# A change to a kernel

A Trainium2 kernel in raw Bass for eight cores. Each change is traced through the code before it is run; then its result is given, and at the end why.

## The inputs

From the reference program:

~~~python
D_MODEL = 1024
BATCH = 1
SEQ = 1024
DEPTH = 1
N_POOL_GROUPS = 4
POOL_WINDOWS = (2, 4, 8, 16)
D_POOL = D_MODEL // 2
POOL_GROUP_DIM = D_POOL // N_POOL_GROUPS
HEAD_DIM = 64
D_ATTN = D_MODEL - D_POOL
N_HEADS = D_ATTN // HEAD_DIM
D_MIX = D_POOL + D_ATTN
D_IN = D_POOL + 3 * D_ATTN
D_FF = ((8 * D_MODEL // 3 + 255) // 256) * 256
CONV_WIDTH = 3
Q_BLOCK = 128
N_MOD = 6
EPS = 1e-6
kernel_name = "hybrid_pool_stickbreaking_convffn_adaln"
_drawn_inputs = setup_inputs
def setup_inputs(seed: int = 0) -> dict:
    key = jax.random.key(seed)
    ks = jax.random.split(key, 20)
    f32 = jnp.float32
    n = lambda k, shape, s: jax.random.normal(k, shape, f32) * s
    return {
        "x": n(ks[0], (BATCH, SEQ, D_MODEL), 1.0),
        "c": n(ks[1], (BATCH, D_MODEL), 1.0),
        "ada_w": n(ks[2], (DEPTH, D_MODEL, N_MOD * D_MODEL), 0.5 * D_MODEL ** -0.5),
        "ada_b": n(ks[3], (DEPTH, N_MOD * D_MODEL), 0.02),
        "norm1_g": 1.0 + n(ks[4], (DEPTH, D_MODEL), 0.05),
        "w_in": n(ks[5], (DEPTH, D_MODEL, D_IN), D_MODEL ** -0.5),
        "pool_w": n(ks[6], (DEPTH, N_POOL_GROUPS, POOL_GROUP_DIM, POOL_GROUP_DIM), POOL_GROUP_DIM ** -0.5),
        "pool_b": n(ks[7], (DEPTH, N_POOL_GROUPS, POOL_GROUP_DIM), 0.02),
        "pool_scale": 1.0 + n(ks[8], (DEPTH, D_POOL), 0.1),
        "q_norm_g": 1.0 + n(ks[9], (DEPTH, HEAD_DIM), 0.05),
        "k_norm_g": 1.0 + n(ks[10], (DEPTH, HEAD_DIM), 0.05),
        "attn_out_g": 1.0 + n(ks[11], (DEPTH, N_HEADS, HEAD_DIM), 0.05),
        "w_out": n(ks[12], (DEPTH, D_MIX, D_MODEL), D_MIX ** -0.5),
        "norm2_g": 1.0 + n(ks[13], (DEPTH, D_MODEL), 0.05),
        "w_up": n(ks[14], (DEPTH, D_MODEL, 2 * D_FF), D_MODEL ** -0.5),
        "conv_w": n(ks[15], (DEPTH, CONV_WIDTH, 2 * D_FF), CONV_WIDTH ** -0.5),
        "conv_b": n(ks[16], (DEPTH, 2 * D_FF), 0.02),
        "w_down": n(ks[17], (DEPTH, D_FF, D_MODEL), D_FF ** -0.5),
    }
def setup_inputs(seed=0):
    import zlib
    import numpy as np
    out = dict(_drawn_inputs(seed))
    spreads = {}
    factors = {'norm1_g': 3.821,
     'pool_b': 8.0,
     'pool_scale': 3.098,
     'q_norm_g': 8.0,
     'k_norm_g': 8.0,
     'attn_out_g': 5.294,
     'norm2_g': 3.852,
     'conv_b': 8.0}
    for name, (base, spread) in spreads.items():
        noise = np.random.default_rng([zlib.crc32(name.encode()), seed]).standard_normal(out[name].shape)
        drawn = base * np.exp(spread * noise) if base else spread * noise
        out[name] = __import__('jax').numpy.asarray(drawn.astype(out[name].dtype))
    for name, factor in factors.items():
        out[name] = (out[name] * factor).astype(out[name].dtype)
    return out
~~~

## The kernel

This version passes the check below. Parts that the changes do not touch are left out, as marked.

~~~python
from contextlib import ExitStack
import numpy as np
import concourse.bass as bass
from concourse import mybir
F32 = mybir.dt.float32
F32R = mybir.dt.float32r
BF16 = mybir.dt.bfloat16
ALU = mybir.AluOpType
ACT = mybir.ActivationFunctionType
AXIS = mybir.AxisListType
P = 128
CORES = 8
# ... lines 13 to 17 left out
POOL_WINDOWS = (2, 4, 8, 16)
HEADS, HD = 8, 64
PAIRS = HEADS * HD // P
DFF = 2816
FT = DFF // P
NB = S // P
CONV_HALO = 2
HALO = 18
RUN = P // 2
HQ, SEG = RUN + CONV_HALO, RUN + HALO
Q, OWN = 2 * HQ, 2 * SEG
QOFF = HALO - CONV_HALO
EPS = 1e-6
MASKED = -1e30
CH = 1024
HALF = 512
STEPS = NB + 1
# ... lines 35 to 40 stand in the diff
SCALE1, SHIFT1, GATE1, SHIFT2, SCALE2, GATE2 = range(6)
ADA_ORDER = (1, 0, 2, 3, 4, 5)
QUARTERS, GATE2_STEPS = 4, 3
KEYS_FIRST, VALUES_FIRST = (1, 2, 3, 4, 0), 3
EARLY = len(KEYS_FIRST)
X_ORDER = (1, 2, 0, 3, 4, 5, 6, 7)
X_NTH = {b: n + 1 for n, b in enumerate(X_ORDER)}
K_NTH = {b: n + 1 for n, b in enumerate(KEYS_FIRST + (5, 6, 7))}
KBUFS = 5
XBUFS = 5
# ... lines 51 to 57 stand in the diff
SUMS_BESIDE = (19, 20)
SUMS_IN = tuple(tuple(range(a, b)) for a, b in ((21, 22), (22, 24), (24, 26), (26, 28), (28, 31), (31, 34), (34, 37), (37, 38), (38, 40)))
OUT_FIRST = 5
GATE2_IN = {6: 0, 9: 1, 12: 2, 15: 3}
FIRST = (("c", KT), ("ident", P))
HEAD = (("scale1_b", KT), ("n1", KT), ("q_g", 1), ("k_g", 1))
PAR = (("of_a", len(MIXED)), ("of_b", len(MIXED)), ("bias_a", len(MIXED)), ("bias_b", len(MIXED)), ("last_a", FIRST_IN),
       ("goes_on", FIRST_IN), ("valid", 1), ("ada_b", 5 * KT), ("n2", KT), ("pool_b", GROUPS), ("pool_s", GROUPS),
       ("out_g", PAIRS), ("conv_w", 3 * 2 * FT), ("conv_b", 2 * FT))
TAB = (("headavg", P), ("tri", P), ("keep", Q), ("invcnt", GROUPS * Q))
TAB2 = (("masks", MASKED_STEPS * HQ),)
def columns_of(fields):
    cols, end = {}, 0
    for name, n in fields:
        cols[name] = slice(end, end + n)
        end += n
    return cols, end
# ... lines 75 to 77 left out
TAB_COL, TAB_END = columns_of(TAB)
# ... lines 79 to 95 left out
OWN_SLOT = {("xr", 5): 1, ("xr", 6): 0, ("xr", 7): 1, ("ada", 38): 0, ("ada", 39): 1}
RING0 = 5
RING1 = 16
def hybrid_layer(nc, w, cb, head, xb, xr, xo, first, par, tab, tab2, g2b, pw, out):
    with ExitStack() as ctx:
        base = (nc.sbuf_base + 31) // 32 * 32
        top = [base]
        def at(name, shape, dt, off):
            return nc.alloc_sbuf_tensor_at(name, shape, dt, offset=off)
        def take(nbytes):
            off = top[0]
            top[0] = (off + nbytes + 31) // 32 * 32
            assert top[0] <= 229368, top[0]
            return off
        def new(name, shape, dt=F32):
            n = 4 if dt != BF16 else 2
            for d in shape[1:]:
# ... lines 113 to 118 stand in the diff
        mask_b = new("mask_b", [P, MASKED_STEPS, HQ], BF16)
        c_act, c_row, head_sb = new("c_act", [P, KT]), new("c_row", [P, D])[:, :], new("first_params", [P, HEAD_END])
        mod_sum = new("mod_sum", [P, 5 * KT])
        modc = new("modc", [P, 5 * KT])
        gain = new("gain", [P, 2 * KT])
        qk_gain = new("qk_gain", [P, 1])
        x_own = new("x_own", [P, KT, OWN])
        ring = [new(f"ring{j}", [P, CH]) for j in range(RING0)]
        kv_at = take(4 * KT * HALF * 4)
        wk_hi, wk_lo, wv_hi, wv_lo = (at(name, [P, KT, HALF], F32R, kv_at + KT * HALF * 4 * j)
                                      for j, name in enumerate(("wk_hi", "wk_lo", "wv_hi", "wv_lo")))
        ring += [at(f"ring{RING0 + j}", [P, CH], F32, kv_at + 4 * CH * j) for j in range(RING1)]
        x_at = take(2 * XBUFS * KT * P * 4)
        x_buf = lambda name, j, shape, dt, off=0: at(name, shape, dt, x_at + 4 * KT * P * j + off)
        x_hi = [x_buf(f"x_hi{b}", X_HOME[b][0], [P, KT, P], F32R) for b in range(NB)]
        x_lo = [x_buf(f"x_lo{b}", X_HOME[b][1], [P, KT, P], F32R) for b in range(NB)]
        x_raw = [x_buf(f"x_raw{b}", X_HOME[b][1], [P, CH], F32) for b in range(NB)]
        v_rows = [x_buf(f"v_rows{b}", XBUFS + b % 4, [P, HALF], F32, HALF * 4 * (b // 4)) for b in range(NB)]
        h_at = take(4 * KT * OWN)
        h_own, mix = at("h_own", [P, KT, OWN], F32, h_at), at("mix", [P, KT, Q], F32, h_at)
        sq, c_line = at("sq", [P, KT, OWN], F32, h_at), at("c_line", [1, D], F32, h_at)
        win_a = at("win_a", [P, GROUPS, OWN], F32, h_at)
        win_b = at("win_b", [P, GROUPS, OWN], F32, h_at + 4 * GROUPS * OWN)
        xss, rstd_x = new("xss", [P, NB]), new("rstd_x", [P, NB])
        shift_b = new("shift_b", [P, 2 * HALF])
        q_pad = new("q_pad", [P, 2, PAIRS, 2, HQ])
        k_at = take(KBUFS * HALF * 4)
        k_rows = [at(f"k_rows{j}", [P, HALF], F32, k_at + HALF * 4 * j) for j in range(KBUFS)]
        kn_at = take(2 * HALF * 4)
        kn = [at(f"kn{j}", [P, HALF], F32, kn_at + HALF * 4 * j) for j in range(2)]
        ksq = kn
        sq_sum = at("sq_sum", [P, OWN], F32, kn_at)
        kT_at = take(2 * HALF * 4)
        kT = [at(f"kT{j}", [P, HALF], F32, kT_at + HALF * 4 * j) for j in range(2)]
        ksum, krstd = new("ksum", [P, HEADS]), new("krstd", [P, HEADS])
        shift_sum = [at("shift_sum_k", [P, HALF], F32, k_at), at("shift_sum_v", [P, HALF], F32, kT_at + HALF * 4)]
        rstd_own = at("rstd_own", [P, OWN], F32, kT_at + HALF * 4)
        tab2_sb = at("tables2", [P, TAB2_END], F32, kn_at + HALF * 4)
        u_cols = new("u_cols", [P, GROUPS, OWN])
        z_at = take(KT * CH * 4)
# ... lines 159 to 164 stand in the diff
        kT_first = at("kT_first", [P, HALF], F32, z_at + HEADS * HQ * 4 * 12)
        v_first = at("v_first", [P, HALF], F32, z_at + HEADS * HQ * 4 * 13)
        ring += [at(f"w_key{j}", [P, CH], F32, z_at + 4 * CH * j) for j in range(KT // 2)]
        ring += [at(f"w_value{j}", [P, CH], F32, z_at + 4 * CH * (KT // 2 + j)) for j in range(KT // 2)]
        ring += [x_buf(f"w_u{g}", g, [P, CH], F32) for g in range(GROUPS)]
        ring += [at(f"rows{j}", [P, CH], F32, z_at + 4 * HEADS * Q * 4 + 4 * CH * j) for j in range(2)]
        qsq = at("qsq", [P, PAIRS * Q], F32, z_at)
        wpool, gate2_b = x_buf("wpool", 0, [P, GROUPS, P], F32), x_buf("gate2_b", 2, [P, D], F32)
        acc = [x_buf(f"gate2_acc{j}", 3, [P, 2, 256], F32, 2048 * j) for j in range(2)]
        osq = x_buf("osq", XBUFS + 4, [P, PAIRS * Q], F32)
        x2T, h2 = zbuf("x2T", 0), zbuf("h2", 1)
        sq2 = zbuf("sq2", 2)
        x2_rows = at("x2_rows", [P, D], F32, z_at + HEADS * Q * 4 * 3)
        out_rows = at("out_rows", [P, D], F32, z_at + HEADS * Q * 4 * 4)
        rstd2 = at("rstd2", [P, Q], F32, z_at + HEADS * Q * 4 * 5)
        wd_hi = [x_buf(f"wd_hi{n}", j, [P, D], F32R) for n, j in enumerate((0, 1, 4))]
        wd_lo = [x_buf(f"wd_lo{n}", XBUFS + j, [P, D], F32R) for n, j in enumerate((0, 1, 4))]
        ffn_at = z_at + HEADS * Q * 4 * 6
        ffn = lambda name, j, n=2, dt=F32: [at(f"{name}{i}", [P, P], dt, ffn_at + 4 * P * (j + i)) for i in range(n)]
        cgate, cval, silu, ff = ffn("cgate", 0), ffn("cval", 2), ffn("silu", 4), ffn("ff", 6)
        ff_hi, ff_lo = ffn("ff_hi", 8, 1 + DOWN_LAG, F32R), ffn("ff_lo", 9 + DOWN_LAG, 1 + DOWN_LAG, F32R)
        ps = ctx.enter_context(nc.psum_tensor("ps", [P, 8, 512], F32))
        KP, VP, KTB, Z0, O0 = 0, 1, 2, 3, 6
        def c_(name, a=0, b=None):
            t, sl = ((head_sb, HEAD_COL[name]) if name in HEAD_COL else (par_sb, PAR_COL[name]) if name in PAR_COL else
                     (tab_sb, TAB_COL[name]) if name in TAB_COL else (first_sb, FIRST_COL[name]))
# ... lines 191 to 193 left out
        ident, headavg, tri = c_("ident"), c_("headavg"), c_("tri")
        def sem(name):
            return ctx.enter_context(nc.semaphore(name))
        s_cb, s_first = sem("c_line_in"), sem("first_in")
        s_par, s_avg, s_tab, s_tab2 = sem("params_in"), sem("head_average_in"), sem("tables_in"), sem("copied_tables_in")
        s_xo, s_g2b, s_pw, s_out = (sem("x_own_in"), sem("gate2_bias_in"), sem("pool_weights_in"), sem("rows_stored"))
        s_ring = [sem(f"ring_in{j}") for j in range(len(ring))]
        s_fill, s_setup = sem("fills_done"), sem("constants_ready")
# ... lines 202 to 209 left out
        s_ownnorm, s_hown = sem("own_x_normed"), sem("h_own_ready")
        s_xin = [sem(f"x_in{b}") for b in range(NB)]
        s_xhi, s_xlo = sem("x_hi_ready"), sem("x_split")
        s_xsq, s_rstdln, s_rstdx = sem("row_squares_summed"), sem("row_rstd_half"), sem("row_rstd_ready")
        s_wkhi, s_wklo, s_wvhi, s_wvlo = (sem("wk_hi_ready"), sem("wk_split"), sem("wv_hi_ready"), sem("wv_split"))
        s_shk, s_shv = sem("shift_products_k_summed"), sem("shift_products_v_summed")
        s_shps, s_shb = sem("shift_row_in_psum"), sem("shift_row_ready")
        s_qk, s_used = sem("q_products"), sem("u_weights_used")
        s_qsq, s_qms, s_qrstd, s_qpad, s_ucols = (sem("q_squared"), sem("q_mean_squares"), sem("q_rstd"), sem("q_ready"),
                                                  sem("u_ready"))
        s_k, s_v, s_kev, s_vev = sem("k_in_psum"), sem("v_in_psum"), sem("k_rows_ready"), sem("v_rows_ready")
        s_kraw, s_vraw = sem("k_raw_out_of_psum"), sem("v_raw_out_of_psum")
        s_ksq, s_ksum, s_krstd, s_kn = sem("k_squared"), sem("k_square_sums"), sem("k_rstd"), sem("k_normed")
        s_kturn, s_kT = sem("k_turned"), sem("kT_ready")
        s_qmixa, s_qmix = sem("mixed_queries_of_run_a"), sem("mixed_queries_ready")
        s_kfirst, s_vfirst = sem("first_block_keys_added"), sem("first_block_values_added")
# ... lines 226 to 231 stand in the diff
        s_osq, s_oms, s_orstd, s_mixo = sem("o_squared"), sem("o_mean_squares"), sem("o_rstd"), sem("o_mix_ready")
        s_proj, s_x2, s_sq2, s_ms2, s_rstd2, s_h2a, s_h2 = (
            sem("out_proj_in_psum"), sem("x2_ready"), sem("x2_squared"), sem("x2_mean_squares"), sem("x2_rstd"),
            sem("h2_scaled"), sem("h2_ready"))
        s_xturn, s_xrows = sem("x2_turned"), sem("x2_rows_ready")
        s_gate, s_val = sem("gate_in_psum"), sem("val_in_psum")
        s_cbase, s_ctap, s_conv = sem("conv_base_ready"), sem("conv_tap_added"), sem("conv_ready")
        s_silu, s_ff, s_ffhi, s_fflo = sem("silu_ready"), sem("ff_ready"), sem("ff_hi_ready"), sem("ff_lo_ready")
        s_wdhi, s_wdlo, s_down = sem("wd_hi_ready"), sem("wd_split"), sem("down_used")
        s_fin, s_rows = sem("ffn_gated"), [sem(f"out_quarter{j}_ready") for j in range(QUARTERS)]
        s_dchain = sem("vector_chain")
        slot_of, fill_of, prev_in = {}, {}, {}
        kv_end = STREAM.index(("out", OUT_FIRST))
        W_SLOT = RING0 + RING1
        fills, holder, n_ring = [0] * len(ring), {}, 0
        for n, chunk in enumerate(STREAM):
# ... lines 248 to 284 left out
        def uc(g):
            return slice(UC * g, UC * g + UC)
        def zps(t, g):
            return ps[:, Z0 + (NU * t + g) % 3, 0:UC]
# ... lines 289 to 308 left out
        def residual(engine, j):
            cols = quarter(j)
            return engine.tensor_tensor(out_rows[:, cols], out_rows[:, cols], x2_rows[:, cols], ALU.add)
# ... lines 312 to 320 left out
        def _(sp):
# ... lines 322 to 324 left out
            for chunk in STREAM:
# ... lines 326 to 356 left out
                if chunk == ("ada", 13):
                    sp.dma_start(tab_sb[:, 0:2 * P], tab[:, 0:2 * P]).then_inc(s_avg, 16)
# ... lines 359 to 370 left out
        def _(pool):
# ... lines 372 to 380 left out
            def pooling():
                u, a, b = (w[:, :, :].rearrange("p g (r t) -> p g r t", r=2) for w in (u_cols, win_a, win_b))
                pool.wait_ge(s_ucols, 2)
                pool.wait_ge(s_loss, NU * 6)
# ... lines 385 to 388 left out
                chained(g_.tensor_tensor(a[:, :, :, 1:], u[:, :, :, 1:], u[:, :, :, 0:SEG - 1], ALU.add))
                chained(g_.tensor_tensor(b[:, 1:, :, 3:], a[:, 1:, :, 3:], a[:, 1:, :, 1:SEG - 2], ALU.add))
                chained(g_.tensor_tensor(a[:, 2:, :, 7:], b[:, 2:, :, 7:], b[:, 2:, :, 3:SEG - 4], ALU.add))
                chained(g_.tensor_tensor(b[:, 3, :, 15:], a[:, 3, :, 15:], a[:, 3, :, 7:SEG - 8], ALU.add))
                inv = c_("invcnt").rearrange("p (g r t) -> p g r t", g=GROUPS, r=2)
                for win, g0 in ((a, 0), (b, 1)):
                    chained(g_.tensor_tensor(win[:, g0::2, :, QOFF:], win[:, g0::2, :, QOFF:], inv[:, g0::2, :, :], ALU.mult))
                    g_.tensor_tensor(u[:, g0::2, :, QOFF:], win[:, g0::2, :, QOFF:], u[:, g0::2, :, QOFF:],
                                     ALU.subtract).then_inc(s_pooled, 1)
            def gate2_sums(j):
                a, summed = acc[j % 2], GATE2_STEPS * j
                both = flat(a[:, :, :])
                for half in range(2):
# ... lines 402 to 406 left out
                    if half == 0:
                        if j >= 2:
                            pool.wait_ge(s_val, gate2_tile[j - 2] + 1)
                        g_.tensor_tensor(both, two, raw(chunk)[:, 512:1024], ALU.add).then_inc(s_g2sum, 1)
                    else:
                        chained(g_.tensor_tensor(two, two, raw(chunk)[:, 512:1024], ALU.add))
                pool.wait_ge(s_g2sum, summed + 1)
                g_.tensor_tensor(both, both, two, ALU.add).then_inc(s_g2sum, 1)
                pool.wait_ge(s_g2sum, summed + 2)
                g_.tensor_tensor(a[:, 0, :], a[:, 0, :], a[:, 1, :], ALU.add).then_inc(s_g2sum, 1)
# ... lines 417 to 427 left out
        def _(act):
            a_ = nc.scalar
            act.preload_act_table_set("silu_and_others")
            for j, bank in enumerate((KTB, KP)):
                act.wait_ge(s_cps, j + 1)
                a_.activation(c_row[:, HALF * j:HALF * j + HALF], ps[:, bank, :], ACT.Silu).then_inc(s_crow, 1)
            act.preload_act_table_set("natural_log_exp_and_others")
            def wk_high(k):
                act.wait_ge(*arrived(("wk", k // 2)))
                act.wait_ge(s_gain, k + 1)
                a_.activation(wk_hi[:, k, :], half_of("wk", k), ACT.Identity, scale=gain[:, k:k + 1]).then_inc(s_wkhi, 1)
            def wv_high(k):
                act.wait_ge(*arrived(("wv", k // 2)))
                a_.activation(wv_hi[:, k, :], half_of("wv", k), ACT.Identity, scale=gain[:, k:k + 1]).then_inc(s_wvhi, 1)
            def x_high(b):
# ... lines 443 to 446 left out
                a_.activation(hi, src, ACT.Identity).then_inc(s_xhi, 1)
            def own_squares():
                act.wait_ge(s_xo, 16)
                a_.activation(sq[:, :, :], x_own[:, :, :], ACT.Square).then_inc(s_sq, 1)
            def own_rstd():
                act.wait_ge(s_ms, 1)
                a_.activation(rstd_own[:, :], ps[:, KTB, 0:OWN], ACT.Ln, bias=EPS, scale=1.0 / D).then_inc(s_msread, 1)
                act.wait_ge(s_msread, 1)
                a_.activation(rstd_own[:, :], rstd_own[:, :], ACT.Exp, scale=-0.5).then_inc(s_rstd, 1)
            def own_tile(k):
# ... lines 457 to 459 left out
                a_.activation(h_own[:, k, :], h_own[:, k, :], ACT.Identity, scale=gain[:, k:k + 1],
                              bias=modc[:, n:n + 1]).then_inc(s_hown, 1)
            def row_rstd(b):
                act.wait_ge(*arrived(("xr", b)))
                a_.activation(raw(("xr", b)), raw(("xr", b)), ACT.Square, accum_out=xss[:, b:b + 1]).then_inc(s_xsq, 1)
                act.wait_ge(s_xsq, b + 1)
                a_.activation(rstd_x[:, b:b + 1], xss[:, b:b + 1], ACT.Ln, bias=EPS, scale=1.0 / D).then_inc(s_rstdln, 1)
                act.wait_ge(s_rstdln, b + 1)
                a_.activation(rstd_x[:, b:b + 1], rstd_x[:, b:b + 1], ACT.Exp, scale=-0.5).then_inc(s_rstdx, 1)
            def shift_row(half):
                act.wait_ge(s_shps, half + 1)
                a_.activation(shift_b[:, HALF * half:HALF * half + HALF], ps[:, KTB, :], ACT.Identity).then_inc(s_shb, 1)
            def query_squares():
                act.wait_ge(s_qk, KT)
                for bank, n, lo in ((Z0, 3 * Q, 0), (Z0 + 1, Q, 3 * Q)):
                    a_.activation(qsq[:, lo:lo + n], ps[:, bank, 0:n], ACT.Square).then_inc(s_qsq, 1)
            def query_rstd():
                for j, (bank, n, lo) in enumerate(((Z0 + 2, 3 * Q, 0), (KTB, Q, 3 * Q))):
                    act.wait_ge(s_qms, j + 1)
                    a_.activation(qsq[:, lo:lo + n], ps[:, bank, 0:n], ACT.Ln, bias=EPS).then_inc(s_qrstd, 1)
                act.wait_ge(s_qrstd, 2)
                a_.activation(qsq[:, :], qsq[:, :], ACT.Exp, scale=-0.5).then_inc(s_qrstd, 1)
            def pooled_input(j, bank, a, b):
                act.wait_ge(s_used, (3, 4)[j])
                a_.activation(u_cols[:, a:b, :], ps[:, bank, 0:(b - a) * OWN].rearrange("p (g t) -> p g t", t=OWN),
                              ACT.Identity).then_inc(s_ucols, 1)
            def key_raw(b):
                act.wait_ge(s_k, K_NTH[b])
                a_.activation(k_rows[b][:, :], k_ps(b), ACT.Identity).then_inc(s_kraw, 1)
            def value_raw(b):
                act.wait_ge(s_v, b + 1)
                a_.activation(v_rows[b][:, :], v_ps(b), ACT.Identity).then_inc(s_vraw, 1)
            def key_squares(b):
                act.wait_ge(s_kev, b + 1)
                if b == 1:
                    act.wait_ge(s_setup, 4)
                if b >= 2:
                    act.wait_ge(s_kturn, b - 1)
                a_.activation(ksq[b % 2][:, :], k_rows[b % KBUFS][:, :], ACT.Square).then_inc(s_ksq, 1)
            def key_rstd(b):
# ... lines 500 to 502 left out
                a_.activation(krstd[:, :], ksum[:, :], ACT.Ln, bias=EPS, scale=1.0 / HD).then_inc(s_krstd, 1)
                act.wait_ge(s_krstd, 2 * b + 1)
                a_.activation(krstd[:, :], krstd[:, :], ACT.Exp, scale=-0.5).then_inc(s_krstd, 1)
            def key_cols(b):
                act.wait_ge(s_kturn, b + 1)
                if b >= 2:
                    act.wait_ge(s_z, NU * (b - 1))
                    act.wait_ge(s_kfirst, min(b - 1, FIRST_IN))
                a_.activation(kT[b % 2][:, :], ps[:, KTB, :], ACT.Identity).then_inc(s_kT, 1)
            def softlog(t):
                for g in range(NU):
                    act.wait_ge(s_z, NU * t + g + 1)
                    if t:
                        act.wait_ge(s_loss, NU * (t - 1) + g + 1)
                    a_.activation(soft[:, uc(g)], zps(t, g), ACT.Abs).then_inc(s_abs, 1)
                for g in range(NU + 1):
                    if g < NU:
                        act.wait_ge(s_abs, NU * t + g + 1)
                        a_.activation(soft[:, uc(g)], soft[:, uc(g)], ACT.Exp, scale=-1.0).then_inc(s_exp, 1)
                    if g:
                        act.wait_ge(s_exp, NU * t + g)
                        a_.activation(soft[:, uc(g - 1)], soft[:, uc(g - 1)], ACT.Ln, bias=1.0).then_inc(s_ln, 1)
            def weights(t):
                for g in range(NU):
                    act.wait_ge(s_e, NU * t + g + 1)
                    if t:
                        act.wait_ge(s_av, t)
                    for r in runs_of(t):
                        bias = 0.0
                        if t in MIXED:
                            n = MIXED.index(t)
                            bias = c_(("bias_a", "bias_b")[r], n, n + 1)
# ... lines 535 to 540 stand in the diff
                    act.wait_ge(s_e, NU * t + g + 1)
                    scale = c_("goes_on", t, t + 1) if t < FIRST_IN else 1.0
                    a_.activation(later_hi[:, uc(g)], later[:, uc(g)], ACT.Identity, scale=scale).then_inc(s_laterhi, 1)
            x_high(1)
            wk_high(0)
            x_high(2)
            wk_high(1)
            x_high(0)
            wk_high(2)
            x_high(3)
            wk_high(3)
            x_high(4)
            for k in range(4, KT):
                wk_high(k)
            own_squares()
            for k in range(6):
                wv_high(k)
# ... lines 558 to 567 left out
            for b in range(VALUES_FIRST):
                value_raw(b)
            shift_row(0)
            key_squares(0)
            key_rstd(0)
            value_raw(3)
            shift_row(1)
            key_squares(1)
            key_rstd(1)
            query_squares()
            query_rstd()
            key_cols(0)
            pooled_input(0, O0, 0, 3)
            for t in range(STEPS):
                softlog(t)
                if t == 0:
                    x_high(5)
# ... lines 585 to 590 stand in the diff
                    key_squares(t + 2)
                    key_rstd(t + 2)
                if t:
                    weights(t)
                else:
                    pooled_input(1, O0 + 1, 3, 4)
                if t + 1 < STEPS:
                    later_high(t)
                if t in (0, 1):
                    x_high(t + 6)
                if t < 3:
                    row_rstd(t + 5)
            act.wait_ge(s_av, STEPS)
            for j in range(2):
                a_.activation(osq[:, 2 * Q * j:2 * Q * j + 2 * Q], ps[:, O0 + j, 0:2 * Q], ACT.Square).then_inc(s_osq, 1)
            for j in range(2):
                act.wait_ge(s_oms, j + 1)
                sl = osq[:, 2 * Q * j:2 * Q * j + 2 * Q]
                a_.activation(sl, ps[:, Z0 + j, 0:2 * Q], ACT.Ln, bias=EPS).then_inc(s_orstd, 1)
                act.wait_ge(s_orstd, 2 * j + 1)
                a_.activation(sl, sl, ACT.Exp, scale=-0.5).then_inc(s_orstd, 1)
            for m in range(KT):
                act.wait_ge(s_x2, m + 1)
                a_.activation(sq2[:, Q * m:Q * m + Q], x2T[:, Q * m:Q * m + Q], ACT.Square).then_inc(s_sq2, 1)
            act.wait_ge(s_ms2, 1)
            a_.activation(rstd2[:, :], ps[:, Z0 + 2, 0:Q], ACT.Ln, bias=EPS, scale=1.0 / D).then_inc(s_rstd2, 1)
            act.wait_ge(s_rstd2, 1)
            a_.activation(rstd2[:, :], rstd2[:, :], ACT.Exp, scale=-0.5).then_inc(s_rstd2, 1)
            act.preload_act_table_set("silu_and_others")
            act.wait_ge(s_first, 16)
            a_.activation(c_act[:, :], c_("c"), ACT.Silu).then_inc(s_cact, 1)
            for j in range(2):
                act.wait_ge(s_xturn, j + 1)
                a_.activation(x2_rows[:, 512 * j:512 * j + 512], ps[:, O0 + j, :], ACT.Identity).then_inc(s_xrows, 1)
            def conv_base(f, half, src, dst, ready):
# ... lines 626 to 629 left out
                a_.activation(runs(dst[f % 2][:, :]), own_rows(src), ACT.Identity,
                              scale=c_("conv_w", 2 * 2 * FT + j, 2 * 2 * FT + j + 1),
                              bias=c_("conv_b", j, j + 1)).then_inc(s_cbase, 1)
            def ff_high(f):
# ... lines 634 to 636 left out
                a_.activation(ff_hi[f % (DOWN_LAG + 1)][:, :], ff[f % 2][:, :], ACT.Identity).then_inc(s_ffhi, 1)
            for f in range(FT):
# ... lines 639 to 644 left out
                a_.activation(wd_hi[f % (DOWN_LAG + 1)][:, :], raw(("down", f)), ACT.Identity).then_inc(s_wdhi, 1)
                act.wait_ge(s_conv, 2 * f + 1)
                a_.activation(silu[f % 2][:, :], cgate[f % 2][:, :], ACT.Silu).then_inc(s_silu, 1)
# ... lines 648 to 650 left out
        def _(dve):
# ... lines 652 to 657 left out
            def add_bias(which):
                a = KT * which
                return v_.tensor_tensor(modc[:, a:a + KT], mod_sum[:, a:a + KT], c_("ada_b", a, a + KT), ALU.add)
# ... lines 661 to 665 left out
            def gain_of(k):
                dve.wait_ge(s_adasum, k + 1)
                v_.tensor_scalar(gain[:, k:k + 1], mod_sum[:, k:k + 1], modc[:, k:k + 1], c_("n1", k, k + 1), ALU.add,
                                 ALU.mult).then_inc(s_gain, 1)
            def shift_of(k):
# ... lines 671 to 674 left out
                v_.tensor_scalar(modc[:, n:n + 1], mod_sum[:, n:n + 1], c_("ada_b", n, n + 1), None,
                                 ALU.add).then_inc(s_shift, 1)
            def wk_low(k):
                dve.wait_ge(s_wkhi, k + 1)
                v_.scalar_tensor_tensor(out=wk_lo[:, k, :], in0=half_of("wk", k), scalar=gain[:, k:k + 1],
                                        in1=wk_hi[:, k, :].bitcast(F32), op0=ALU.mult,
                                        op1=ALU.subtract).then_inc(s_wklo, 1)
            def wv_low(k):
                dve.wait_ge(s_wvhi, k + 1)
                v_.scalar_tensor_tensor(out=wv_lo[:, k, :], in0=half_of("wv", k), scalar=gain[:, k:k + 1],
                                        in1=wv_hi[:, k, :].bitcast(F32), op0=ALU.mult,
                                        op1=ALU.subtract).then_inc(s_wvlo, 1)
            def x_low(b):
                dve.wait_ge(s_xhi, X_NTH[b])
                src, hi, lo = x_cols(b)
                v_.tensor_tensor(lo, src, hi.bitcast(F32), ALU.subtract).then_inc(s_xlo, 1)
            def shift_product(kind, k):
# ... lines 692 to 696 left out
                else:
                    dve.wait_ge(done, k)
                    ins = v_.scalar_tensor_tensor(out=total[:, :], in0=half_of(kind, k), scalar=modc[:, n:n + 1],
                                                  in1=total[:, :], op0=ALU.mult, op1=ALU.add)
                ins.then_inc(done, 1)
            def normed_rows(dst, src, b, cols):
                return v_.scalar_tensor_tensor(out=dst, in0=src, scalar=rstd_x[:, b:b + 1], in1=shift_b[:, cols],
                                               op0=ALU.mult, op1=ALU.add)
# ... lines 705 to 727 left out
            def key_sums(b):
# ... lines 729 to 731 left out
                v_.tensor_reduce(ksum[:, :], ksq[b % 2][:, :].rearrange("p (h d) -> p h d", d=HD), AXIS.X,
                                 ALU.add).then_inc(s_ksum, 1)
# ... lines 734 to 738 left out
            def losses(t):
                for g in range(NU):
                    dve.wait_ge(s_ln, NU * t + g + 1)
                    if t:
                        dve.wait_ge(s_e, NU * (t - 1) + g + 1)
                    v_.scalar_tensor_tensor(out=loss[:, uc(g)], in0=zps(t, g), scalar=0.0, in1=soft[:, uc(g)],
                                            op0=ALU.max, op1=ALU.add).then_inc(s_loss, 1)
            def later_sums(t):
                for g in range(NU):
                    dve.wait_ge(s_loss, NU * t + g + 1)
                    if t == 0:
                        v_.tensor_copy(later[:, uc(g)], loss[:, uc(g)]).then_inc(s_later, 1)
                        continue
                    dve.wait_ge(s_laterlo, NU * (t - 1) + g + 1)
                    scale = c_("goes_on", t - 1, t) if t <= FIRST_IN else 1.0
                    v_.scalar_tensor_tensor(out=later[:, uc(g)], in0=later[:, uc(g)], scalar=scale, in1=loss[:, uc(g)],
                                            op0=ALU.mult, op1=ALU.add).then_inc(s_later, 1)
            def later_low(t):
                for g in range(NU):
                    dve.wait_ge(s_laterhi, NU * t + g + 1)
                    scale = c_("goes_on", t, t + 1) if t < FIRST_IN else 1.0
# ... lines 760 to 765 stand in the diff
                else:
                    dve.wait_ge(done, b)
                    ins = v_.scalar_tensor_tensor(out=total[:, :], in0=src[:, :], scalar=c_("last_a", b, b + 1), in1=total[:, :],
                                                  op0=ALU.mult, op1=ALU.add)
                ins.then_inc(done, 1)
            def pick_keys(b):
                dve.wait_ge(s_kT, b + 1)
                pick(kT_first, kT[b % 2], b, s_kfirst)
            def pick_values(b):
                dve.wait_ge(s_vev, b + 1)
                pick(v_first, v_rows[b], b, s_vfirst)
            def mixed_queries(n):
                q = q_mix[n][:, :, :, :].rearrange("p h m t -> p (h m) t")
                a, b = (q_pad[:, :, :, r, :].rearrange("p h m t -> p (h m) t") for r in range(2))
                v_.tensor_scalar(q, a, c_("of_a", n, n + 1), None, ALU.mult).then_inc(s_qmixa, 1)
                dve.wait_ge(s_qmixa, n + 1)
                v_.scalar_tensor_tensor(out=q, in0=b, scalar=c_("of_b", n, n + 1), in1=q, op0=ALU.mult,
                                        op1=ALU.add).then_inc(s_qmix, 1)
            def pool_maps():
                dve.wait_ge(s_y, 1)
                for g in range(GROUPS):
                    v_.tensor_scalar(mix[:, g, :], y_ps(g), c_("pool_b", g, g + 1), c_("pool_s", g, g + 1), ALU.add,
                                     ALU.mult).then_inc(s_mixp, 1)
            def gate2_quarter(j, f):
# ... lines 790 to 792 left out
                v_.tensor_tensor(gate2_b[:, cols], gate2_ps(f), gate2_b[:, cols], ALU.add).then_inc(s_g2, 1)
            def padded_queries():
                dve.wait_ge(s_qrstd, 3)
                dve.wait_ge(s_setup, 1)
# ... lines 797 to 808 left out
            chained(v_.tensor_scalar(modc[:, 0:KT], c_("scale1_b"), 1.0, None, ALU.add))
            v_.scalar_tensor_tensor(out=qk_gain[:, :], in0=c_("q_g"), scalar=HD ** -0.5, in1=c_("k_g"),
                                    op0=ALU.mult, op1=ALU.mult).then_inc(s_setup, 1)
# ... lines 812 to 835 left out
            v_.tensor_reduce(sq_sum[:, :], sq[:, :, :].rearrange("p k t -> p t k"), AXIS.X, ALU.add).then_inc(s_sqsum, 1)
# ... lines 837 to 839 left out
            for k in range(1, KT):
# ... lines 841 to 848 left out
                                     ALU.mult).then_inc(s_ownnorm, 1)
                if k == 4:
                    dve.wait_ge(s_fill, 2)
                    v_.tensor_scalar(negones[:, :], ones[:, :], -1.0, None, ALU.mult).then_inc(s_setup, 1)
                    dve.wait_ge(s_first, 16)
                    v_.tensor_copy(ident_b[:, :], ident).then_inc(s_setup, 1)
                if k == 5:
                    dve.wait_ge(s_tab2, 16)
                    v_.tensor_copy(flat(mask_b[:, :, :]), tab2_sb[:, TAB2_COL["masks"]]).then_inc(s_setup, 1)
            for k in range(3):
                shift_product("wv", k)
            key_rows(0)
            shift_product("wv", 3)
            key_sums(0)
            shift_product("wv", 4)
            key_norm(0)
            for k in range(5, KT):
# ... lines 866 to 871 stand in the diff
            key_rows(3)
            key_norm(1)
            for n in SUMS_BEFORE[1]:
                ada_sum(n)
            for b in range(2):
                value_rows(b)
            padded_queries()
            value_rows(2)
            dve.wait_ge(s_qpad, 4)
            for n in range(2):
                mixed_queries(n)
            key_rows(4)
            value_rows(3)
            for t in range(STEPS):
                if t:
                    later_low(t - 1)
                losses(t)
                if t == 8:
# ... lines 890 to 895 stand in the diff
                    for n in SUMS_BESIDE:
                        ada_sum(n)
                    value_rows(4)
                if t < 6:
                    key_sums(t + 2)
                if t in (2, 3, 4):
                    key_rows(t + 3)
                elif t in (5, 6, 7):
                    value_rows(t)
                if t < 6:
                    key_norm(t + 2)
                if t == 1:
                    dve.wait_ge(s_z, NU * MIXED[0] + NU)
                    mixed_queries(2)
                if t < FIRST_IN:
                    pick_keys(t)
                    pick_values(t)
# ... lines 913 to 919 left out
            v_.scalar_tensor_tensor(out=gain[:, KT:2 * KT], in0=modc[:, KT * SCALE2:KT * SCALE2 + KT], scalar=1.0,
                                    in1=c_("n2"), op0=ALU.add, op1=ALU.mult).then_inc(s_mod, 1)
# ... lines 922 to 927 left out
            for m in range(KT):
                dve.wait_ge(s_proj, min(3 * (m // 3) + 3, KT))
                v_.scalar_tensor_tensor(out=runs(x2T[:, Q * m:Q * m + Q]), in0=runs(proj_ps(m)),
                                        scalar=modc[:, KT * GATE1 + m:KT * GATE1 + m + 1], in1=taken(x_own[:, m, :]),
                                        op0=ALU.mult, op1=ALU.add).then_inc(s_x2, 1)
            def shifted(k):
# ... lines 934 to 936 left out
                v_.scalar_tensor_tensor(out=h2[:, sl], in0=h2[:, sl], scalar=modc[:, col:col + 1], in1=c_("keep"),
                                        op0=ALU.add, op1=ALU.mult).then_inc(s_h2, 1)
# ... lines 939 to 946 left out
            def taps(f, half, dst):
# ... lines 948 to 951 left out
                for j in (1, 0):
                    col = 2 * FT * j + FT * half + f
                    ins = v_.scalar_tensor_tensor(out=runs(d[:, :]), in0=runs(src)[:, :, j:j + RUN],
                                                  scalar=c_("conv_w", col, col + 1), in1=runs(d[:, :]), op0=ALU.mult, op1=ALU.add)
# ... lines 956 to 960 left out
            def ff_low(f):
# ... lines 962 to 965 left out
                v_.tensor_tensor(ff_lo[j][:, :], ff[f % 2][:, :], ff_hi[j][:, :].bitcast(F32),
                                 ALU.subtract).then_inc(s_fflo, 1)
            for f in range(FT):
# ... lines 969 to 973 left out
                v_.tensor_tensor(wd_lo[j][:, :], raw(("down", f)), wd_hi[j][:, :].bitcast(F32),
                                 ALU.subtract).then_inc(s_wdlo, 1)
# ... lines 976 to 998 left out
        def _(pe):
# ... lines 1000 to 1002 left out
            def add(dst, lhsT, rhs):
                return t_.matmul(dst, lhsT, rhs, start=False, stop=True, skip_group_check=True)
# ... lines 1005 to 1011 left out
            def column_tile(dst, chunk, moving):
                pe.wait_ge(*arrived(chunk))
                for k in range(KT):
                    mm = t_.matmul(dst, raw(chunk, k), moving(k), start=(k == 0), stop=(k == KT - 1))
                return mm
# ... lines 1017 to 1024 left out
            def keys(b, k):
# ... lines 1026 to 1030 left out
                mm = products(b, k, k_ps(b), wk_hi, wk_lo)
                if k == KT - 1:
                    mm.then_inc(s_k, 1)
            def values(b, k):
# ... lines 1035 to 1038 left out
                mm = products(b, k, v_ps(b), wv_hi, wv_lo)
                if k == KT - 1:
                    mm.then_inc(s_v, 1)
# ... lines 1042 to 1044 left out
            def queries(k):
                pe.wait_ge(s_hown, k + 1)
                pe.wait_ge(*arrived(("q", k // 2)))
                for m in range(PAIRS):
                    mm = add(ps[:, Z0 + m // 3, Q * (m % 3):Q * (m % 3) + Q], half_of("q", k)[:, P * m:P * m + P],
                             taken(h_own[:, k, :]))
                mm.then_inc(s_qk, 1)
# ... lines 1052 to 1055 left out
            def query_means():
                pe.wait_ge(s_avg, 16)
# ... lines 1058 to 1061 left out
            def turn_keys(b):
# ... lines 1063 to 1068 left out
                for p in range(PAIRS):
                    mm = t_.transpose(ps[:, KTB, P * p:P * p + P], kn[b % 2][:, P * p:P * p + P], ident)
                mm.then_inc(s_kturn, 1)
            def scores(t):
                if t == NB:
                    pe.wait_ge(s_kfirst, FIRST_IN)
                else:
                    pe.wait_ge(s_kT, t + 1)
                keys_of = kT_first if t == NB else kT[t % 2]
                if t in MIXED:
                    pe.wait_ge(s_qmix, MIXED.index(t) + 1)
                q = q_mix[MIXED.index(t)] if t in MIXED else q_pad[:, :, :, runs_of(t)[0], :]
                for g in range(NU):
                    if NU * t + g >= 3:
                        pe.wait_ge(s_attn, NU * t + g - 2)
                    for p in range(2 * g, 2 * g + 2):
                        mm = t_.matmul(zps(t, g)[:, Q * (p % 2):Q * (p % 2) + Q], keys_of[:, P * p:P * p + P], q[:, :, p, :],
                                       start=(p % 2 == 0), stop=True, skip_group_check=True)
                    if t < MASKED_STEPS:
                        mm = add(zps(t, g).rearrange("p (h t) -> p h t", t=HQ), ident_b[:, :], bc(mask_b[:, t, :], [P, UH, HQ], 1))
# ... lines 1089 to 1096 stand in the diff
                        mm = add(zps(t, g), negones[:, :], later_lo[:, uc(g)])
                    mm.then_inc(s_e, 1)
            def outputs(t):
                if t == NB:
                    pe.wait_ge(s_vfirst, FIRST_IN)
                else:
                    pe.wait_ge(s_vev, t + 1)
                pe.wait_ge(s_attn, NU * t + NU)
                v = v_first if t == NB else v_rows[t]
                a, b = runs_of(t)[0], runs_of(t)[-1] + 1
                for h in range(HEADS):
                    p, rows = h // 2, slice(HD * (h % 2), HD * (h % 2) + HD)
                    mm = add(ps[rows, O0 + p // 2, Q * (p % 2) + HQ * a:Q * (p % 2) + HQ * b], v[:, HD * h:HD * h + HD],
                             attn[:, h, a:b, :].rearrange("p r t -> p (r t)"))
                mm.then_inc(s_av, 1)
            def project(m, es):
                if 0 in es:
                    pe.wait_ge(*arrived(("out", m)))
                for e in es:
                    mm = add(proj_ps(m), raw(("out", m), e), mix[:, e, :])
                return mm
# ... lines 1118 to 1161 left out
            pe.wait_ge(s_setup, 4)
# ... lines 1163 to 1169 left out
            for t in range(1, STEPS):
# ... lines 1171 to 1178 left out
                if t < NB:
                    done, end = FILL_TO[t - 1][1] if t > 1 else 0, FILL_TO[t]
# ... lines 1181 to 1187 left out
            for g in range(GROUPS):
                mm = t_.matmul(y_ps(g), wpool[:, g, :], taken(u_cols[:, g, :]), start=True, stop=True)
            mm.then_inc(s_y, 1)
# ... lines 1191 to 1212 left out
            for m in range(KT):
                pe.wait_ge(s_sq2, m + 1)
                mm = t_.matmul(ps[:, Z0 + 2, 0:Q], ones[:, :], sq2[:, Q * m:Q * m + Q], start=(m == 0), stop=(m == KT - 1))
            mm.then_inc(s_ms2, 1)
            for m in range(KT):
                for r in range(2):
                    mm = t_.matmul(ps[RUN * r:RUN * r + RUN, O0 + m // 4, P * (m % 4):P * (m % 4) + P],
                                   x2T[:, Q * m + HQ * r + CONV_HALO:Q * m + HQ * r + HQ], ident, start=(m % 4 == 0),
                                   stop=True, skip_group_check=True)
                if m % 4 == 3:
                    mm.then_inc(s_xturn, 1)
            def up(f, half):
# ... lines 1225 to 1230 left out
                mm = column_tile(dst, chunk, lambda k: h2[:, Q * k:Q * k + Q])
                if half and f in GATE2_IN:
                    mm = gate2_rows(GATE2_IN[f], f)
                mm.then_inc(s_gate if half == 0 else s_val, 1)
            def down(f, halves=range(2)):
# ... lines 1236 to 1238 left out
                for h in halves:
                    for j, (a, b) in enumerate(parts):
# ... lines 1241 to 1243 left out
                        mm = t_.matmul(ps[:, KP + h, :], a[n][:, :], b[n][:, 512 * h:512 * h + 512],
                                       start=(f == 0 and j == 0), stop=(f == FT - 1 and j == 2))
                    if h or f == FT - 1:
                        mm.then_inc(s_down, 1)
            for kind in ("gate", "val"):
                pe.wait_ge(*arrived((kind, 0)))
            for k in range(KT):
                pe.wait_ge(s_h2, k + 1)
                for half, (kind, ready) in enumerate((("gate", s_gate), ("val", s_val))):
                    mm = t_.matmul(up_ps(0, half), raw((kind, 0), k), h2[:, Q * k:Q * k + Q], start=(k == 0),
                                   stop=(k == KT - 1))
                    if k == KT - 1:
                        mm.then_inc(ready, 1)
# ... lines 1257 to 1266 left out
def lay_out(i):
# ... lines 1268 to 1288 left out
    par, tab = (np.zeros((P, end), np.float32) for end in (PAR_END, TAB_END))
    fill = {
        "tri": np.where(r >= r.T, -1.0, 0.0), "headavg": (r // HD == r.T // HD) / float(HD),
# ... lines 1292 to 1295 left out
    for name, a in fill.items():
        dst, cols = (par, PAR_COL) if name in PAR_COL else (tab, TAB_COL)
# ... lines 1298 to 1305 left out
def core_arrays(n, xT, par, tab):
# ... lines 1307 to 1317 left out
    tab[:, TAB_COL["invcnt"]] = np.concatenate(inv).astype(np.float32)
    tab[:, TAB_COL["keep"]] = np.where(pos >= 0, 1.0, 0.0)
# ... lines 1320 to 1329 left out
def build_program(nc):
    n_w = sum(c[0] not in ROWS_IN for c in STREAM)
    shapes = {"w": (n_w, P, CH), "cb": (1, D), "head": (P, HEAD_END), "xb": (NB, P, CH), "xr": (NB, P, D), "xo": (P, KT, OWN),
              "first": (P, FIRST_END), "par": (P, PAR_END), "tab": (P, TAB_END), "tab2": (P, TAB2_END), "g2b": (P, D), "pw": (P, GROUPS, P)}
# ... lines 1334 to 1351 left out
~~~

## The check

Each version is built for the chip and then run in the instruction-level simulator with its race detector on. The run must end, and the outputs must be finite and agree with the reference within bounds. A version can fail by a data race, a semaphore race, a deadlock, NaN or inf, wrong values, a read of memory that it has not written, or a refusal by the build. The simulator fills memory that was never written with NaN and refuses most reads of bytes that still belong to an earlier tile.

## Change 1, to the kernel above

~~~diff
--- before.py
+++ after.py
@@ -35,6 +35,7 @@
 MIXED = (1, 2, 3)
 FIRST_IN = 4
 MASKED_STEPS = 6
+SPLIT = range(1, 7)
 UH = HEADS // 2
 UC = UH * HQ
 NU = 2
@@ -51,7 +52,7 @@
 X_HOME = {**{b: (b, XBUFS + b) for b in range(EARLY)}, 5: (0, 1), 6: (3, 2), 7: (4, XBUFS + 4)}
 UNITS = (("k", 5), ("k", 6), ("k", 7), ("v", 5), ("v", 6), ("v", 7))
 FILL = [(kind, b, k) for kind, b in UNITS for k in range(KT)]
-FILL_TO = {1: (4, 8), 2: (11, 15), 3: (19, 22), 4: (26, 29), 5: (33, 36), 6: (40, 44), 7: (48, 48)}
+FILL_TO = {1: (6, 8), 2: (13, 15), 3: (20, 22), 4: (27, 29), 5: (34, 36), 6: (41, 43), 7: (48, 48)}
 POOL_IN = 1
 DOWN_LAG = 2
 SUMS_BEFORE = ((16, 17), (18,))
@@ -113,6 +114,7 @@
                 n *= d
             return at(name, shape, dt, take(n))
         first_sb, par_sb, tab_sb = new("first", [P, FIRST_END]), new("params", [P, PAR_END]), new("tables", [P, TAB_END])
+        tri_r = at("tri_r", [P, P], F32R, top[0] - (4 * TAB_END + 31) // 32 * 32 + 4 * TAB_COL["tri"].start)
         ones = new("ones", [P, P])
         negones = new("negones", [P, P], F32R)
         zeros_b, ident_b = new("zeros_b", [P, 512], BF16), new("ident_b", [P, P], BF16)
@@ -159,6 +161,7 @@
         zbuf = lambda name, j, dt=F32: at(name, [P, HEADS * Q], dt, z_at + HEADS * Q * 4 * j)
         half_z = lambda name, j, dt=F32: at(name, [P, HEADS * HQ], dt, z_at + HEADS * HQ * 4 * j)
         soft, loss, later = half_z("soft", 0), half_z("loss", 1), half_z("later", 2)
+        loss_hi, loss_lo = half_z("loss_hi", 0, F32R), half_z("loss_lo", 1, F32R)
         attn = at("attn", [P, HEADS, 2, HQ], F32, z_at + HEADS * HQ * 4 * 4)
         later_hi, later_lo = half_z("later_hi", 6, F32R), half_z("later_lo", 7, F32R)
         q_mix = [at(f"q_mix{t}", [P, 2, PAIRS, HQ], F32, z_at + HEADS * HQ * 4 * j) for t, j in zip(MIXED, (3, 14, 3))]
@@ -226,6 +229,7 @@
         s_z, s_abs, s_exp, s_ln, s_loss = (sem("scores_ready"), sem("abs_ready"), sem("exp_ready"), sem("softlog_ready"),
                                            sem("loss_ready"))
         s_laterhi, s_laterlo = sem("later_hi_ready"), sem("later_lo_ready")
+        s_losshi, s_losslo = sem("loss_hi_ready"), sem("loss_lo_ready")
         s_later, s_e, s_attn, s_av = sem("later_ready"), sem("exponent_ready"), sem("attn_ready"), sem("attn_used")
         s_pool, s_pooled, s_y, s_mixp = (sem("pool_step"), sem("pooled_ready"), sem("pool_map_in_psum"),
                                          sem("pool_mix_ready"))
@@ -535,6 +539,10 @@
                         ins = a_.activation(attn[:, UH * g:UH * g + UH, r, :], zps(t, g).rearrange("p (h t) -> p h t", t=HQ), ACT.Exp,
                                             bias=bias)
                     ins.then_inc(s_attn, 1)
+            def loss_high(t):
+                for g in range(NU):
+                    act.wait_ge(s_loss, NU * t + g + 1)
+                    a_.activation(loss_hi[:, uc(g)], loss[:, uc(g)], ACT.Identity).then_inc(s_losshi, 1)
             def later_high(t):
                 for g in range(NU):
                     act.wait_ge(s_later, NU * t + g + 1)
@@ -585,6 +593,8 @@
                     value_raw(4)
                 if t + 1 < NB:
                     key_cols(t + 1)
+                if t in SPLIT:
+                    loss_high(t)
                 if t == 0:
                     weights(t)
                 if t < 6:
@@ -760,6 +770,11 @@
                     v_.scalar_tensor_tensor(out=later_lo[:, uc(g)], in0=later[:, uc(g)], scalar=scale,
                                             in1=later_hi[:, uc(g)].bitcast(F32), op0=ALU.mult,
                                             op1=ALU.subtract).then_inc(s_laterlo, 1)
+            def loss_low(t):
+                for g in range(NU):
+                    dve.wait_ge(s_losshi, NU * (t - SPLIT[0]) + g + 1)
+                    v_.tensor_tensor(loss_lo[:, uc(g)], loss[:, uc(g)], loss_hi[:, uc(g)].bitcast(F32),
+                                     ALU.subtract).then_inc(s_losslo, 1)
             def pick(total, src, b, done):
                 if b == 0:
                     ins = v_.tensor_scalar(total[:, :], src[:, :], c_("last_a", 0, 1), None, ALU.mult)
@@ -866,6 +881,8 @@
                 shift_product("wv", k)
             key_rows(1)
             key_rows(2)
+            dve.wait_ge(s_avg, 16)
+            v_.tensor_copy(tri_r[:, :], tri).then_inc(s_setup, 1)
             for n in SUMS_BEFORE[0]:
                 ada_sum(n)
             key_sums(1)
@@ -890,6 +907,8 @@
                     pool_maps()
                 if t + 1 < STEPS:
                     later_sums(t)
+                if t in SPLIT:
+                    loss_low(t)
                 if t < 3:
                     x_low(t + 5)
                 if t == 0:
@@ -1089,8 +1108,15 @@
                     mm.then_inc(s_z, 1)
             def exponents(t):
                 for g in range(NU):
-                    pe.wait_ge(s_loss, NU * t + g + 1)
-                    mm = add(zps(t, g), tri, loss[:, uc(g)])
+                    if t in SPLIT:
+                        pe.wait_ge(s_setup, 5)
+                        pe.wait_ge(s_losshi, NU * (t - SPLIT[0]) + g + 1)
+                        add(zps(t, g), tri_r[:, :], loss_hi[:, uc(g)])
+                        pe.wait_ge(s_losslo, NU * (t - SPLIT[0]) + g + 1)
+                        mm = add(zps(t, g), tri_r[:, :], loss_lo[:, uc(g)])
+                    else:
+                        pe.wait_ge(s_loss, NU * t + g + 1)
+                        mm = add(zps(t, g), tri, loss[:, uc(g)])
                     if t:
                         pe.wait_ge(s_laterlo, NU * (t - 1) + g + 1)
                         add(zps(t, g), negones[:, :], later_hi[:, uc(g)])
~~~

### Trace

1. Hunks in the diff's order.
- `SPLIT = range(1, 7)`, steps 1 to 6.
- `FILL_TO`: the first number of steps 1 to 6 changes; the ends of steps 4, 5, 6 stay 29, 36 or go 44 to 43.
- `tri_r`: F32R name over part of `tab_sb`.
- `loss_hi`, `loss_lo`: F32R names over half slots 0 and 1.
- Semaphores `s_losshi`, `s_losslo`.
- ACT: `loss_high(t)` after `key_cols(t + 1)`.
- DVE: `loss_low(t)` after `later_sums(t)`; a copy into `tri_r` with a fifth `s_setup` increment.
- PE: `exponents(t)` uses two F32R products for t in SPLIT, in banks 3 to 5.

2. Does `tri_r` name the bytes of `tri`? `take` rounds each allocation up to 32 bytes, and `tab_sb` is the last of the three in its tuple. TAB_END is 128 + 128 + 132 + 528 = 916 columns, 3664 bytes, rounded to 3680. `top[0] - 3680` is therefore the start of `tab_sb`, and adding 4·128 = 512 gives the first `tri` column. The width is 128 columns. The address is exact, 4-byte aligned, and no space is consumed.

3. Who fills those bytes before the copy? SP issues `tab_sb[:, 0:2 * P]` with `s_avg` at `("ada", 13)`, and DVE has `dve.wait_ge(s_avg, 16)`. Could this wait block? The DMA comes at chunk 13, while DVE next sums chunks 16 and 17. If sums up to 15 come earlier, the ring can advance to 13 without anything behind this wait. The order in STREAM and the earlier sums are left out; the printed numbers favour the wait closing. The other part of the table (`s_tab`) is loaded in lines left out.

4. The copy works in place, same address and element by element. Even in the two-port mode each half reads and writes its own positions, so the overlap hazard in the Trainium skill's "VectorE: DVE Perf Modes", which concerns shifted operands, does not arise. The values are -1 and 0, exact in F32R. `exponents(0)`, `(7)` and `(8)` still read `tri` as F32. For t = 0 the PE waits on `s_loss`, incremented by DVE instructions far behind the copy in its one queue. `query_means` reads the `headavg` columns 0 to 127, disjoint.

5. `s_setup`: the printed DVE increments are qk_gain 1, negones 2, ident_b 3, mask_b 4, and now tri_r 5. The copy stands after the k loop, so the waits for 1 and 4 still mean the same four instructions. PE waits for 5 before each read of `tri_r`. If a left-out line on another engine incremented it too, unordered with these, 4 would already have been ambiguous.

6. `loss_hi` lies over `soft`. For t = 1, g = 0:
- `losses` reads `soft[:, uc(0)]` and raises `s_loss` to 3.
- `loss_high(1)` waits for NU·1 + 0 + 1 = 3, then writes.

So DVE's read and ACT's own Ln write are both past. Who overwrites next? `softlog(2)` waits `s_loss` at 3, which says nothing about the PE's new read. But ACT runs `weights(1)` before `softlog(2)`, and it waits `s_e` at 3 and 4. `s_e` comes from the last product of the group on PE, after the `loss_hi` product and after `s_losslo`, hence after DVE's read of `loss_hi`. This would be the tempting hole; `act.wait_ge(s_e, NU * t + g + 1)` covers it. For t = 6 the same with 13 and 14.

7. `loss_lo` lies over `loss`. ACT reads `loss` in `loss_high`; `loss_low` waits `s_losshi` at NU·(t - 1) + g + 1: 1 and 2 for t = 1, 5 and 6 for t = 3, 11 and 12 for t = 6. ACT emits exactly two per SPLIT step. The other reader is `later_sums(t)`, on DVE, immediately before. It needs the unrounded loss and comes first in program order. Is the overwrite safe without a wait on `s_later`? For g = 0 `later_sums(t)` at g = 1 lies between; for g = 1 `loss_low` at g = 0 lies between. The skill page says the next Vector op does not start until the pipe empties unless exposed conditions apply, and its measured staleness is read-after-write, not this direction. The queue is strict FIFO. The values are right; only a detector demanding a semaphore even here would object.

8. `losses(t + 1)` overwrites `loss` after waiting `s_e` of step t, which follows the `loss_lo` product. Its zps bank is the next score bank, unchanged. In `exponents`, PE writes the same bank as before with ACT's and DVE's readings of zps(t, g) already finished by `s_loss`.

9. Operands: `tri_r` and `loss_hi`/`loss_lo` are F32R on both sides, 128 by 264 columns, below 512, and each is written by an instruction with F32R output. High plus low keeps the loss to nearly fp32, times -1 or 0. The sign and the triangle are unchanged. DVE's two SBUF inputs start at partition 0. The values are in order.

10. Does a cycle appear? `exponents(t)` now waits for ACT's `loss_high(t)`, which stands behind `key_cols(t + 1)`, whose waits include `s_kturn` at t + 2. That needs `turn_keys(t + 1)` on PE before `exponents(t)`. Its inputs come from `key_norm(t + 1)`, done in DVE's step t - 1, so it can be early. The PE lines 1171 to 1178 and 1181 to 1187 are left out. ACT already placed `key_cols(t + 1)` ahead of `weights(t)`, which fits a turn before the exponents, but the printed lines do not prove it.

11. Fill: t = 2 now reaches 13, in unit ("k", 6); `x_low(6)` is in DVE step 1. t = 3 reaches 20, in ("k", 7); `x_low(7)` is in step 2. t = 6 reaches 41, starting ("v", 7) in the first part. With two alternating banks it needs `value_rows(5)`, DVE step 5: finished. With one bank for every unit, ("v", 7) would need `value_rows(6)`, which stands behind `loss_low(6)`; that could close a loop through `key_cols(7)`. The bank functions are left out. Coverage is continuous: each step begins at the former end (8, 15, 22, 29, 36, 43) and ends at 48.

12. DVE side of the same question: `loss_low(t)` blocks `key_sums(t + 2)`, which needs `key_squares(t + 2)`, behind `loss_high(t)` on ACT. `loss_high(t)` needs only `s_loss`, raised earlier on DVE. `later_low(t)` in the next step waits for `later_high(t)`, behind `weights(t)`, behind `s_e` of t, behind `loss_low(t)`, all earlier. No loop from printed lines.

13. Weighing: no printed fault. The riskiest new access is PE's read of `loss_hi` against the next Abs into `soft`, closed by the `s_e` wait in `weights`. Remaining doubts are the hidden PE order (a deadlock) and the unwaited in-place overwrite of `loss` (a race report). The forecast is that the version passes.

Verdict before the run: it passes the check (chance of passing: 77 in 100).

### Result

The version read memory that it had not written, or went out of bounds.

~~~text
RuntimeError: Attempt to read data for sbuf tensor tables_51 (id: 8) accessed memory that's potentially conflicting with
  - tri_r_52 (line 105, 
~~~

## Trying a fix

The message refuses a read made through tables_51, id 8, which is `tab_sb`, because the bytes belong to tri_r_52. The 105 is a line number given for `tri_r`; the rest is cut. `tri_r` lies exactly over table columns 128 to 255, and the new `tensor_copy` makes it their owner. Step 4 compared the values and the order, not the names. DVE queues the copy before `losses(0)`, so `exponents(0)`, whose `s_loss` wait is later, reads `tri` under the old name; steps 7 and 8 do too. That read is likely the one refused, since `headavg` ends at column 127. Every read after the copy has to use the new name. A bitcast of `tri_r` keeps the F32 product for those steps and takes no space. The wait for `s_setup` at 5 is moved to cover all steps.

~~~diff
--- before.py
+++ after.py
@@ -1109,6 +1109,6 @@
             def exponents(t):
                 for g in range(NU):
+                    pe.wait_ge(s_setup, 5)
                     if t in SPLIT:
-                        pe.wait_ge(s_setup, 5)
                         pe.wait_ge(s_losshi, NU * (t - SPLIT[0]) + g + 1)
                         add(zps(t, g), tri_r[:, :], loss_hi[:, uc(g)])
@@ -1117,5 +1117,5 @@
                     else:
                         pe.wait_ge(s_loss, NU * t + g + 1)
-                        mm = add(zps(t, g), tri, loss[:, uc(g)])
+                        mm = add(zps(t, g), tri_r[:, :].bitcast(F32), loss[:, uc(g)])
                     if t:
                         pe.wait_ge(s_laterlo, NU * (t - 1) + g + 1)
~~~

Steps 0, 7 and 8 now read the triangle under its owner's name, with the exact values 0 and -1. The fifth setup increment precedes `losses(0)` on DVE, so waiting for it adds no cycle. If ownership is kept per tensor rather than per byte, the later `headavg` read would still be refused. The hidden filling order and the in-place `loss_lo` write remain risks that the first fault may have hidden. Chance of passing: 72 in 100.

The patched version passed the check.

The pass confirms that the triangle may be read under `tri_r` after the copy, and that the lines it leaves alone hold. The patched version was not run on a chip. The bitcast only quiets the check, since address, values and product stay the same, and nothing of the change is given up. No run tested the hoisted `s_setup` wait alone, so its need is unproven; `s_loss` already comes from DVE work queued after the copy.

## Why change 1 failed

The rule comes from the stated check: the simulator "refuses most reads of bytes that still belong to an earlier tile". Before the change `tri` had one name, so no product could read it under a stale one. The copy's own read comes before its write changes the owner, and it survives in the patched version.

By the code, a chip would read the right values either way: the address is the same, and -1 and 0 are unchanged by F32R rounding.

The trace in hindsight. Step 4 went wrong. It wrote that "`exponents(0)`, `(7)` and `(8)` still read `tri` as F32", then closed on queue order and on values, as if two names for the same bytes were interchangeable. Step 2 had already established the exact overlap. Steps 6 and 7 asked who overwrites `soft` and `loss`; the question of which name owns the bytes was not put to `tri`.

The doubts in steps 7 and 10 to 12, a race on `loss` and a hidden cycle, concern lines that the patched version keeps, and it passed. Step 7 did misstate the skill page, though: "exposed" belongs to that page's hang condition, and the page says that a next Vector op which is not held can start before the pipe is empty, so the flush was no ground for that overwrite. Step 13's "no printed fault" fails on the reads of `tri`.

To carry over. When a change adds a second name over bytes of a live buffer and writes through it, list every later read of those bytes under the old name that comes before the old name writes them again, including the branches that the new path does not take. `soft` and `loss` are safe in this way: `softlog` and `losses` write them anew before anything reads them under those names, while nothing writes `tri` again. In this simulator most such reads are refused even when address, order and value are right.
